# A change to a kernel

A Trainium2 kernel in Tile for eight cores. Each change is traced through the code before it is run; then its result is given, and at the end why.

## The inputs

From the reference program:

~~~python
D_MODEL = 1024
BATCH = 1
SEQ = 512
DEPTH = 2
N_MIXERS = 2
N_A_LAYERS = (DEPTH + 1) // 2
N_B_LAYERS = DEPTH // 2
CONV_KERNEL = 31
POOL_WINDOWS = (2, 4, 8, 16)
N_POOL_GROUPS = len(POOL_WINDOWS)
POOL_GROUP_DIM = D_MODEL // N_POOL_GROUPS
D_FF = ((8 * D_MODEL // 3 + 127) // 128) * 128
FFN_CONV_KERNEL = 3
RMS_EPS = 1e-6
LN_EPS = 1e-5
kernel_name = "hybrid_conformerconv_msnpool_convffn"
_drawn_inputs = setup_float32
def setup_float32(seed: int = 0) -> dict:
    key = jax.random.key(0)
    ks = jax.random.split(key, 24)
    f32 = jnp.float32
    D, G, Cg = D_MODEL, N_POOL_GROUPS, POOL_GROUP_DIM
    nrm = lambda k, shape, sc: jax.random.normal(k, shape, f32) * sc
    gain = lambda k, shape: 1.0 + 0.05 * jax.random.normal(k, shape, f32)
    return {
        "x": jax.random.normal(ks[0], (BATCH, SEQ, D), f32),
        "norm_mix": gain(ks[1], (DEPTH, D)),
        "norm_ffn": gain(ks[2], (DEPTH, D)),
        "conv_w_pw1": nrm(ks[3], (N_A_LAYERS, D, 2 * D), D ** -0.5),
        "conv_b_pw1": nrm(ks[4], (N_A_LAYERS, 2 * D), 0.02),
        "conv_w_dw": nrm(ks[5], (N_A_LAYERS, CONV_KERNEL, D), CONV_KERNEL ** -0.5),
        "conv_b_dw": nrm(ks[6], (N_A_LAYERS, D), 0.02),
        "conv_ln_g": gain(ks[7], (N_A_LAYERS, D)),
        "conv_ln_b": nrm(ks[8], (N_A_LAYERS, D), 0.02),
        "conv_w_pw2": nrm(ks[9], (N_A_LAYERS, D, D), D ** -0.5),
        "conv_b_pw2": nrm(ks[10], (N_A_LAYERS, D), 0.02),
        "pool_w": nrm(ks[11], (N_B_LAYERS, G, Cg, Cg), Cg ** -0.5),
        "pool_b": nrm(ks[12], (N_B_LAYERS, D), 0.02),
        "pool_scale": gain(ks[13], (N_B_LAYERS, D)),
        "ffn_w_up": nrm(ks[14], (DEPTH, D, 2 * D_FF), D ** -0.5),
        "ffn_w_dw": nrm(ks[15], (DEPTH, FFN_CONV_KERNEL, D_FF), FFN_CONV_KERNEL ** -0.5),
        "ffn_b_dw": nrm(ks[16], (DEPTH, D_FF), 0.02),
        "ffn_w_down": nrm(ks[17], (DEPTH, D_FF, D), D_FF ** -0.5),
        "final_norm": gain(ks[18], (D,)),
    }
def setup_float32(seed=0):
    import zlib
    import numpy as np
    out = dict(_drawn_inputs(seed))
    spreads = {}
    factors = {'conv_b_pw1': 4.253,
     'conv_ln_b': 5.035,
     'conv_b_pw2': 3.193,
     'pool_b': 4.289,
     'ffn_b_dw': 4.644}
    for name, (base, spread) in spreads.items():
        noise = np.random.default_rng([zlib.crc32(name.encode()), seed]).standard_normal(out[name].shape)
        drawn = base * np.exp(spread * noise) if base else spread * noise
        out[name] = __import__('jax').numpy.asarray(drawn.astype(out[name].dtype))
    for name, factor in factors.items():
        out[name] = (out[name] * factor).astype(out[name].dtype)
    return out
def setup_inputs():
    return {k: jnp.asarray(v).astype(jnp.bfloat16) for k, v in setup_float32(0).items()}
~~~

## The kernel

This version passes the check below.

~~~python
from concourse import mybir
import concourse.bass as bass
import ml_dtypes
import numpy as np
BF = mybir.dt.bfloat16
F32 = mybir.dt.float32
I32 = mybir.dt.int32
ALU = mybir.AluOpType
ACT = mybir.ActivationFunctionType
NCH = 2
D = 1024
S = 512
P = 128
KT = 8
FFC = 352
MT = [(0, 128), (128, 128), (256, 96)]
TW = S // NCH
TS = TW // 8
HALO = 16
RMS_EPS = 1e-6
LN_EPS = 1e-5
WINS = (2, 4, 8, 16)
ALL = ("core_a", "core_b", "hbm")
def input_shard_spec():
    return {
        "conv_w_dw": (None, None, ALL),
        "conv_b_dw": (None, ALL),
        "ffn_w_dw": (None, None, ALL),
        "ffn_b_dw": (None, ALL),
        "ffn_w_down": (None, ALL, None),
    }
def kernel(tc, ins, outs):
    nc = tc.nc
    out = outs[0]
    x = ins["x"]
    TT, TSC, STT = nc.vector.tensor_tensor, nc.vector.tensor_scalar, nc.vector.scalar_tensor_tensor
    MM = nc.tensor.matmul
    with (
        tc.manual_schedule(),
        tc.sbuf_pool(name="w", bufs=1) as wp,
        tc.sbuf_pool(name="a", bufs=1) as ap_,
        tc.sbuf_pool(name="t", bufs=2) as tp,
        tc.psum_pool(name="pu", bufs=3) as pu,
        tc.psum_pool(name="pd", bufs=2) as pd,
        tc.psum_pool(name="pc", bufs=1) as pc,
    ):
        NX = S // P
        xt = [wp.tile([P, D], BF, name=f"xt{j}") for j in range(NX)]
        for j in range(2):
            nc.sync.dma_start(out=xt[j][:], in_=x[0, j * P:(j + 1) * P, :])
        pa = wp.tile([P, P], BF, name="pa")
        nc.vector.memset(pa[:], 0.0)
        nc.scalar.dma_start(out=pa[0:16, :], in_=ins["norm_mix"].rearrange("l (k p) -> (l k) p", p=P))
        nc.scalar.dma_start(out=pa[16:47, :], in_=ins["conv_w_dw"][0])
        nc.scalar.dma_start(out=pa[47:48, :], in_=ins["conv_b_dw"][0:1, :])
        ident = wp.tile([P, P], BF, name="ident")
        nc.gpsimd.memset(ident[:], 1.0)
        nc.gpsimd.affine_select(out=ident[:], in_=ident[:], compare_op=ALU.is_equal, fill=0.0, base=0,
                                pattern=[[-1, P]], channel_multiplier=1)
        ones = wp.tile([P, P], BF, name="ones")
        nc.vector.memset(ones[:], 1.0 / D)
        half = wp.tile([P, P], F32, name="half")
        nc.vector.memset(half[:], 0.5)
        pb = wp.tile([P, P], BF, name="pb")
        nc.vector.memset(pb[:], 0.0)
        tiny = wp.tile([P, 1], F32, name="tiny")
        nc.vector.memset(tiny[:], 0.0)
        nc.scalar.activation(tiny[:], tiny[:], ACT.Tanh)
        eps = {}
        for e in (RMS_EPS, LN_EPS):
            b = np.float32(8 * e).astype(ml_dtypes.bfloat16)
            if float(b) > 8 * e:
                b = np.nextafter(b, ml_dtypes.bfloat16(0))
            a = np.nextafter(b, ml_dtypes.bfloat16(1))
            n = int(round(P * (8 * e - float(b)) / (float(a) - float(b))))
            t = wp.tile([P, 64], BF, name=f"eps{len(eps)}")
            nc.gpsimd.memset(t[:], float(b))
            if n:
                nc.gpsimd.memset(t[0:n, :], float(a))
            eps[e] = t
        pid = nc.partition_id()
        SYNC = mybir.DependencyInfo(mybir.DependencyClass.Sync, mybir.DependencyReason.DATA)
        w1 = wp.tile([P, KT, 2, P], BF, name="w1")
        for h in (1, 0):
            nc.sync.dma_start(
                out=w1[:, :, h, :],
                in_=ins["conv_w_pw1"][0, :, bass.ds(pid * P + h * D, P)].rearrange("(k p) e -> p k e", p=P))
        for j in range(2, NX):
            nc.sync.dma_start(out=xt[j][:], in_=x[0, j * P:(j + 1) * P, :])
        nc.sync.dma_start(out=pb[0:2, :], in_=ins["conv_b_pw1"][0].rearrange("(h e) -> h e", h=2)[:, bass.ds(pid * P, P)])
        r8 = lambda n: ins[n].rearrange("l (k p) -> (l k) p", p=P)
        for i, n in enumerate(["conv_ln_g", "conv_ln_b"]):
            nc.scalar.dma_start(out=pb[8 + 8 * i:16 + 8 * i, :], in_=r8(n))
        nc.scalar.dma_start(out=pb[24:40, :], in_=r8("norm_ffn"))
        fw = ins["ffn_w_dw"]
        fb = ins["ffn_b_dw"]
        for m, (m0, mw) in enumerate(MT):
            nc.scalar.dma_start(out=pb[64 + 8 * m:70 + 8 * m, 0:mw], in_=fw[:, :, m0:m0 + mw].rearrange("l t f -> (l t) f"))
            nc.scalar.dma_start(out=pb[70 + 8 * m:72 + 8 * m, 0:mw], in_=fb[:, m0:m0 + mw])
        for i, n in enumerate(["conv_b_pw2", "pool_b", "pool_scale"]):
            nc.scalar.dma_start(out=pb[40 + 8 * i:48 + 8 * i, :], in_=r8(n))
        w2 = wp.tile([P, KT, D], BF, name="w2")
        wup = [wp.tile([P, KT, 2, FFC], BF, name="wup0"), w2[:, :, 0:2 * FFC].rearrange("p k (h f) -> p k h f", h=2)]
        wdn = [wp.tile([P, 3, D], BF, name=f"wdn{l}") for l in range(2)]
        pw = wp.tile([P, 4, 2, 256], BF, name="pw")
        npw = wp.tile([P, 4, 2, 256], BF, name="npw")
        plsb = wp.tile([P, D], BF, name="plsb")
        gfb = wp.tile([P, 256], BF, name="gfb")
        queue = []
        def big(out_, in_):
            d = nc.sync.dma_start(out=out_, in_=in_)
            if len(queue) >= 2:
                tc.add_manual_dep(d.ins, queue[-2].ins.name, SYNC, reason="two weight loads in flight")
            queue.append(d)
        def load_w2():
            for i in range(4):
                big(w2[:, 2 * i:2 * i + 2, :], ins["conv_w_pw2"][0, 256 * i:256 * (i + 1), :].rearrange("(k p) e -> p k e", p=P))
        def load_up(l):
            for i in range(2):
                for h in range(2):
                    big(wup[l][:, 4 * i:4 * i + 4, h, :],
                        ins["ffn_w_up"][l, 512 * i:512 * (i + 1), bass.ds(pid * FFC + h * 2816, FFC)].rearrange("(k p) f -> p k f", p=P))
        def load_dn(l):
            big(wdn[l][:, 0:2, :], ins["ffn_w_down"][l, 0:256, :].rearrange("(k p) e -> p k e", p=P))
            big(wdn[l][0:96, 2, :], ins["ffn_w_down"][l, 256:352, :])
        def load_pool():
            big(pw[:], ins["pool_w"][0].rearrange("g (k p) e -> p g k e", p=P))
            big(plsb[:], ins["pool_scale"][0:1, :].partition_broadcast(P))
            for q in range(4):
                big(gfb[q * TS:(q + 1) * TS, :], ins["final_norm"][q * 256:(q + 1) * 256].unsqueeze(0).partition_broadcast(TS))
        load_w2()
        load_up(0)
        load_dn(0)
        load_pool()
        AB = [pc.tile([P, 512], F32, name=f"A{c}") for c in range(NCH)]
        def params(src, name):
            ps = pd.tile([P, P], BF, name="dn")
            nc.tensor.transpose(ps[:], src[:], ident[:])
            o = wp.tile([P, P], F32, name=name)
            nc.vector.tensor_copy(o[:], ps[:])
            return o
        prA = params(pa, "prA")
        gmix = [prA[:, 0:8], prA[:, 8:16]]
        wdw = prA[:, 16:47]
        bdw = prA[:, 47:48]
        diag = wp.tile([P, 31, P], BF, name="diag")
        def diags(k0, k1):
            nc.gpsimd.affine_select(out=diag[:, k0:k1, :], in_=wdw[:, k0:k1].unsqueeze(2).to_broadcast([P, k1 - k0, P]),
                                    compare_op=ALU.is_equal, fill=0.0, base=0,
                                    pattern=[[0, k1 - k0], [-1, P]], channel_multiplier=1)
        def bc(col, w):
            return col.unsqueeze(2).to_broadcast([P, KT, w])
        def bk(row, w, k=KT):
            return row.unsqueeze(1).to_broadcast([P, k, w])
        def sums(c, w):
            return AB[c][:, 0:KT * w].rearrange("p (k t) -> p k t", k=KT)
        MS = pc.tile([P, 8, 64], F32, name="ms")
        slots = []
        def stat(w):
            slots.append(w)
            return MS[:, len(slots) % 8, 0:w]
        def meansq(sq, w, e=None):
            ps = stat(w)
            if e:
                MM(ps, ones[:], eps[e][:, 0:w], start=True, stop=False)
            for k in range(KT):
                MM(ps, ones[:], sq[:, k, :], start=(k == 0 and not e), stop=(k == KT - 1))
            return ps
        def rsqrt(v, w):
            y = tp.tile([P, w], F32, name="ry")
            a = tp.tile([P, w], F32, name="ra")
            b = tp.tile([P, w], F32, name="rb")
            yield TSC(y[:].bitcast(I32), v.bitcast(I32), -0.5, float(0x5F3759DF), ALU.mult, ALU.add)
            yield TT(a[:], y[:], y[:], ALU.mult)
            yield TT(a[:], a[:], v, ALU.mult)
            yield TSC(b[:], a[:], 0.375, -1.25, ALU.mult, ALU.add)
            yield TT(b[:], b[:], a[:], ALU.mult)
            yield STT(y[:], b[:], 1.875, y[:], ALU.add, ALU.mult)
            return y
        def drain(gen):
            while True:
                try:
                    next(gen)
                except StopIteration as e:
                    return e.value
        XT = [ap_.tile([P, KT, TW], BF, name=f"XT{c}") for c in range(NCH)]
        ss = [wp.tile([P, 2], F32, name=f"ss{c}") for c in range(NCH)]
        sqd = wp.tile([P, D], BF, name="sqd")
        def xpose(c):
            for i in range(2):
                j = 2 * c + i
                ps = pd.tile([P, KT, P], BF, name="dn")
                for k in range(KT):
                    nc.tensor.transpose(ps[:, k, :], xt[j][:, k * P:(k + 1) * P], ident[:])
                nc.scalar.activation(sqd[:], xt[j][:], ACT.Square, scale=1.0 / 32, accum_out=ss[c][:, i:i + 1])
                nc.vector.tensor_copy(XT[c][:, :, i * P:(i + 1) * P], ps[:])
                yield 0.9, 0
            TSC(ss[c][:], ss[c][:], RMS_EPS, None, ALU.add)
        def rhalf(c, rs):
            dr = tp.tile([P, 2, P], F32, name="dr")
            ps = pd.tile([P, TW], F32, name="dn")[:]
            for i in range(2):
                TSC(dr[:, i, :], ident[:], rs[:, i:i + 1], None, ALU.mult)
            for i in range(2):
                MM(ps[:, i * P:(i + 1) * P], half[:], dr[:, i, :], start=True, stop=True)
            return ps
        diags(0, 8)
        xpg = xpose(0)
        for _ in xpg:
            pass
        steps = rsqrt(ss[0][:], 2)
        rs0 = None
        for k in range(KT):
            if k < 4:
                nc.gpsimd.tensor_scalar(w1[:, k + 4, 1, :], w1[:, k + 4, 1, :], gmix[0][:, k + 4:k + 5], None, ALU.mult)
                TSC(w1[:, k, 1, :], w1[:, k, 1, :], gmix[0][:, k:k + 1], None, ALU.mult)
            if rs0 is None:
                try:
                    next(steps)
                except StopIteration as e:
                    rs0 = e.value
        for k in range(KT):
            TSC(w1[:, k, 0, :], w1[:, k, 0, :], gmix[0][:, k:k + 1], None, ALU.mult)
        for k0 in (8, 16, 24):
            diags(k0, min(k0 + 8, 31))
        ub = ap_.tile([P, 30 + S], BF, name="ub")
        nc.vector.memset(ub[:, 0:30], 0.0)
        prB = params(pb, "prB")
        lng, lnb = [prB[:, 8 + 8 * i:16 + 8 * i] for i in range(2)]
        gffn = [prB[:, 24:32], prB[:, 32:40]]
        fdw = [[[prB[:, 64 + 8 * m + 3 * l + t:65 + 8 * m + 3 * l + t] for t in range(3)] for m in range(3)] for l in range(2)]
        fdb = [[prB[:, 70 + 8 * m + l:71 + 8 * m + l] for m in range(3)] for l in range(2)]
        b2h = wp.tile([P, KT], BF, name="b2h")
        nc.vector.tensor_copy(b2h[:], prB[:, 40:48])
        sbf = wp.tile([P, KT], F32, name="sbf")
        TT(sbf[:], prB[:, 48:56], prB[:, 56:64], ALU.mult)
        sbh = wp.tile([P, KT], BF, name="sbh")
        nc.vector.tensor_copy(sbh[:], sbf[:])
        sbl = wp.tile([P, KT], BF, name="sbl")
        TT(sbl[:], sbf[:], sbh[:], ALU.subtract)
        b1h = wp.tile([P, 2], F32, name="b1h")
        TSC(b1h[:], prB[:, 0:2], 0.5, None, ALU.mult)
        ict = wp.tile([P, 4, 2, 2 * TS], F32, name="ict")
        for g, w in enumerate(WINS):
            nc.gpsimd.memset(ict[:, g, :, :], 1.0 / w)
            for t in range(w - 1):
                nc.gpsimd.memset(ict[:, g, :, t:t + 1], 1.0 / (t + 1))
        ic0 = ap_.tile([P, 4, 2, TS], F32, name="ic0")
        ics = [ic0[:], ict[:, :, :, TS:]]
        acts = [ap_.tile([P, 3, 2 + S], BF, name=f"act{l}") for l in range(2)]
        for l in range(2):
            nc.gpsimd.memset(acts[l][:, :, 0:2], 0.0)
        SND = [ap_.tile([P, 9, KT, TS], BF, name=f"snd{c}") for c in range(NCH)]
        nc.gpsimd.memset(SND[0][:, 0, :, :], 0.0)
        NPC = 2
        MPP = KT // NPC
        U = [ap_.tile([P, 8, TS], BF, name=f"U_{c}") for c in range(NCH)]
        H1 = [[ap_.tile([P, 8, KT, TS], BF, name=f"H1_{l}_{c}") for c in range(NCH)] for l in range(2)]
        RCV = [[[ap_.tile([P, 8, MPP, TS], BF, name=f"rcv{l}_{c}_{q}") for q in range(NPC)]
                for c in range(NCH)] for l in range(2)]
        RCH = [[ap_.tile([P, 8, MPP, HALO], BF, name=f"rch{c}_{q}") for q in range(NPC)] for c in range(NCH)]
        XH = [ap_.tile([P, 9, KT, HALO], BF, name=f"xh_{c}") for c in range(NCH)]
        Y = [ap_.tile([P, 8, 256], BF, name=f"Y_{c}") for c in range(NCH)]
        allb = [t[:] for t in U + XH + H1[0] + H1[1] + Y] + [t[:] for l in RCV for c in l for t in c] + [t[:] for c in RCH for t in c]
        nsem = NCH * (1 + 1 + 1 + 2 * NPC + 1 + NPC + 1)
        with tc.collective(replica_groups=[list(range(8))], shared_outs=allb, sems=nsem) as cc:
            sems = list(cc.sems)
            def send(dst, src, **kw):
                s = sems.pop()
                inc = cc.remote_dma_broadcast_einops(dst, src, remote_sem=s, **kw)
                cc.wait_inc(s, inc, acquire=[dst])
            def allgather(dst, h):
                send(dst[:].rearrange("p r k t -> p r (k t)"), h[:].rearrange("p k t -> p (k t)"), repeat="R p f -> S p R f")
            done = set()
            def until(flag):
                while flag not in done:
                    yield 0, 0.1
            xown = [ap_.tile([P, KT, TS], BF, name=f"xown{c}") for c in range(NCH)]
            hi = {(1, c): ap_.tile([P, KT, HALO + TS], BF, name=f"x1h{c}") for c in range(NCH)}
            lo = {}
            for c in range(NCH):
                for i in (2, 3):
                    hi[i, c] = ap_.tile([P, KT, TS], BF, name=f"x{i}h{c}")
                for i in (1, 2, 3):
                    lo[i, c] = ap_.tile([P, KT, TS], BF, name=f"x{i}l{c}")
            def split(i, c, src):
                h = hi[i, c][:, :, HALO:] if i == 1 else hi[i, c][:]
                nc.scalar.copy(h, src)
                TT(lo[i, c][:], src, h, ALU.subtract)
            def norm(c, src, w, gain, name):
                sq = tp.tile([P, KT, w], BF, name="sq")
                nc.scalar.activation(sq[:], src, ACT.Square)
                hg = tp.tile([P, KT, w], F32, name="hg")
                TT(hg[:], src, bc(gain, w), ALU.mult)
                yield 0, 0.5
                ps = meansq(sq, w, RMS_EPS)
                yield 0.3, 0.2
                y = drain(rsqrt(ps, w))
                h = tp.tile([P, KT, w], BF, name=name)
                TT(h[:], hg[:], bk(y[:], w), ALU.mult)
                yield 0, 1.7
                return h
            def conv_a(c):
                if c:
                    yield 0, 2.0
                    yield from xpose(c)
                    yield 0, 1.0
                    rs = drain(rsqrt(ss[c][:], 2))
                    yield 0, 1.0
                else:
                    rs = rs0
                sw = {}
                for h in (1, 0):
                    pp = pu.tile([P, TW], F32, name="up")[:]
                    for k in range(KT):
                        MM(pp, w1[:, k, h, :], XT[c][:, k, :], start=(k == 0), stop=(k == KT - 1))
                    if h:
                        rh = rhalf(c, rs)
                    sw[h] = tp.tile([P, TW], F32, name=f"sw{h}")
                    nc.scalar.copy(sw[h][:], pp)
                    TT(sw[h][:], sw[h][:], rh, ALU.mult)
                    if h:
                        th = tp.tile([P, TW], F32, name="th")
                        nc.scalar.activation(th[:], sw[1][:], ACT.Tanh, bias=b1h[:, 1:2])
                        nc.gpsimd.tensor_scalar(th[:], th[:], 1.0, None, ALU.add)
                    yield 1.05, 0
                o = c * TW
                STT(ub[:, 30 + o:30 + o + TW], sw[0][:], b1h[:, 0:1], th[:], ALU.add, ALU.mult)
                nc.gpsimd.tensor_copy(xown[c][:], XT[c][:, :, bass.ds(pid * TS, TS)])
                if c == 0:
                    nc.gpsimd.tensor_copy(ic0[:], ict[:, :, :, bass.ds((pid + 7) // 8 * TS, TS)])
                yield 0, 1.3
                pv = pu.tile([P, TW], F32, name="up")[:]
                for k in range(31):
                    MM(pv, diag[:, k, :], ub[:, o + k:o + k + TW], start=(k == 0), stop=(k == 30))
                    if k % 8 == 7:
                        yield 1.05, 0
                v = tp.tile([P, TW], BF, name="v")
                nc.scalar.activation(v[:], pv, ACT.Identity, bias=bdw)
                done.add(("conv", c))
                yield 0.9, 0.4
                send(U[c][:], v[:].rearrange("p (s t) -> p s t", s=8), rearrange="R p S t -> S p R t")
            def conv_b(c):
                yield 0, 1.3
                u = U[c]
                mean = meansq(u, TS)
                yield 0.25, 0.2
                dl = tp.tile([P, KT, TS], F32, name="dl")
                TT(dl[:], u[:], bk(mean, TS), ALU.subtract)
                po = sums(c, TS)
                MM(po, ident[:], xown[c][:], start=True, stop=False)
                MM(po, ident[:], bc(b2h[:], TS), start=False, stop=False)
                yield 0.35, 0.2
                sq = tp.tile([P, KT, TS], BF, name="sq")
                nc.scalar.activation(sq[:], dl[:], ACT.Square)
                TT(dl[:], dl[:], bc(lng, TS), ALU.mult)
                yield 0, 0.45
                ps = meansq(sq, TS, LN_EPS)
                yield 0.3, 0.2
                r = drain(rsqrt(ps, TS))
                TT(dl[:], dl[:], bk(r[:], TS), ALU.mult)
                TT(dl[:], dl[:], bc(lnb, TS), ALU.add)
                yield 0, 2.1
                vv = tp.tile([P, KT, TS], BF, name="vv")
                nc.scalar.activation(vv[:], dl[:], ACT.Silu)
                yield 0, 0.4
                for m in range(KT):
                    for k in range(KT):
                        MM(po[:, m, :], w2[:, k, m * P:(m + 1) * P], vv[:, k, :], start=False, stop=(m == KT - 1 and k == KT - 1))
                yield 1.75, 0.1
                h = yield from norm(c, po, TS, gffn[0], "h")
                allgather(H1[0][c], h)
                split(1, c, po)
                yield 0, 0.8
                send(XH[c][:, 1:9, :, :].rearrange("p r k t -> p r (k t)"), hi[1, c][:, :, TS:], repeat="R p k t -> S p R (k t)")
                if c == 0:
                    nc.gpsimd.memset(XH[c][:, 0, :, :], 0.0)
                else:
                    yield from until(("xh", 0))
                    nc.gpsimd.tensor_copy(XH[c][:, 0, :, :], XH[c - 1][:, 8, :, :])
                nc.gpsimd.tensor_copy(hi[1, c][:, :, 0:HALO], XH[c][:, bass.ds(pid, 1), :, :].squeeze(1))
                done.add(("xh", c))
                if c == NCH - 1:
                    load_up(1)
                    load_dn(1)
                yield 0, 1.4
            def fold_pool():
                yield 0, 27.0
                for k in range(2):
                    TT(pw[:, :, k, :], pw[:, :, k, :], plsb[:].rearrange("p (g e) -> p g e", g=4), ALU.mult)
                    yield 0, 2.0
                TSC(npw[:], pw[:], -1.0, None, ALU.mult)
            def ffn(l, c):
                if c:
                    yield from until(("up", l, c - 1))
                H = H1[l][c]
                act = acts[l]
                hid = tp.tile([P, 3, TW], BF, name="hid")
                o = 2 + c * TW
                def up(m, h):
                    m0, mw = MT[m]
                    pp = pu.tile([P, TW], F32, name="up")
                    for k in range(KT):
                        MM(pp[0:mw, :], wup[l][:, k, h, m0:m0 + mw], H[:, :, k, :], start=(k == 0), stop=(k == KT - 1))
                    return pp
                sgs = []
                for m, (m0, mw) in enumerate(MT):
                    pA = up(m, 0)
                    yield 1.05, 0
                    nc.scalar.activation(act[0:mw, m, o:o + TW], pA[0:mw, :], ACT.Identity)
                    t0 = tp.tile([P, TW], F32, name=f"t0{m}")
                    nc.scalar.activation(t0[0:mw, :], pA[0:mw, :], ACT.Identity, bias=fdb[l][m][0:mw], scale=fdw[l][m][2][0:mw])
                    STT(t0[0:mw, :], act[0:mw, m, o - 1:o - 1 + TW], fdw[l][m][1][0:mw], t0[0:mw, :], ALU.mult, ALU.add)
                    STT(t0[0:mw, :], act[0:mw, m, o - 2:o - 2 + TW], fdw[l][m][0][0:mw], t0[0:mw, :], ALU.mult, ALU.add)
                    sgs.append((t0, tp.tile([P, TW], F32, name=f"sg{m}")))
                for m, (m0, mw) in enumerate(MT):
                    t0, sg = sgs[m]
                    nc.scalar.activation(sg[0:mw, :], t0[0:mw, :], ACT.Silu)
                    pG = up(m, 1)
                    yield 1.05, 0
                    TT(hid[0:mw, m, :], pG[0:mw, :], sg[0:mw, :], ALU.mult)
                done.add(("up", l, c))
                if l and c == 0:
                    yield from until(("snd", 1))
                snd = SND[c]
                if l == 0 and c:
                    yield from until(("snd", 0))
                    nc.gpsimd.tensor_copy(snd[:, 0, :, HALO:], SND[c - 1][:, 8, :, HALO:])
                pq = {}
                def down(i, ks):
                    if i not in pq:
                        pq[i] = pd.tile([P, 2, TW], F32, name="dn") if i < 2 else pu.tile([P, 2, TW], F32, name="up")
                    for j in range(2):
                        for k in ks:
                            mw = MT[k][1]
                            MM(pq[i][:, j, :], wdn[l][0:mw, k, (2 * i + j) * P:(2 * i + j + 1) * P], hid[0:mw, k, :],
                               start=(k == 0 and j == 0), stop=(k == 2 and j == 1))
                for i in range(3):
                    down(i, (0, 1))
                    yield 0.55, 0
                for i in range(4):
                    down(i, (2,) if i < 3 else (0, 1, 2))
                    dst = snd[:, 1:9, 2 * i:2 * i + 2, :]
                    src = pq[i][:].rearrange("p m (s t) -> p s m t", s=8)
                    if i % 2 == 0:
                        nc.scalar.copy(dst, src)
                    else:
                        nc.scalar.copy(dst[:, :, 0, :], src[:, :, 0, :])
                        nc.vector.tensor_copy(dst[:, :, 1, :], src[:, :, 1, :])
                    yield (0.27, 0) if i < 3 else (0.8, 0)
                    if i % 2:
                        q = i // 2
                        ms = slice(q * MPP, (q + 1) * MPP)
                        if i == 3:
                            yield 0, 0.4
                        send(RCV[l][c][q][:], snd[:, 1:9, ms, :], rearrange="R p S m w -> S p R m w")
                        if l == 0:
                            sh = tp.tile([P, 8, MPP, HALO], BF, name="sh")
                            nc.gpsimd.tensor_copy(sh[:], snd[:, 0:8, ms, HALO:])
                            send(RCH[c][q][:], sh[:], rearrange="R p S m w -> S p R m w")
                if l == 0:
                    done.add(("snd", c))
            def reduce(l, c):
                W = TS + (HALO if l == 0 else 0)
                A = sums(c, W)
                i = 1 if l == 0 else 3
                MM(A, ident[:], hi[i, c][:], start=True, stop=False)
                MM(A[:, :, W - TS:], ident[:], lo[i, c][:], start=False, stop=False)
                yield 0.35, 1.2
                for q in range(NPC):
                    ks = slice(q * MPP, (q + 1) * MPP)
                    for r in range(8):
                        MM(A[:, ks, W - TS:], ident[:], RCV[l][c][q][:, r, :, :], start=False, stop=(l == 1 and q == NPC - 1 and r == 7))
                    yield 0.5, 0
                if l == 0:
                    for q in range(NPC):
                        ks = slice(q * MPP, (q + 1) * MPP)
                        for r in range(8):
                            MM(A[:, ks, 0:HALO], ident[:], RCH[c][q][:, r, :, :], start=False, stop=(q == NPC - 1 and r == 7))
                    yield 0.5, 0
                return A
            def pool_mix(c):
                yield from until(("xh", c))
                A = yield from reduce(0, c)
                hp = yield from norm(c, A, TS + HALO, gmix[1], "hp")
                split(2, c, A[:, :, HALO:])
                Sm = pu.tile([P, KT, TS], F32, name="up")[:]
                for g, w in enumerate(WINS):
                    for j in range(w):
                        MM(Sm[:, 2 * g:2 * g + 2, :], ident[:], hp[:, 2 * g:2 * g + 2, HALO - j:HALO - j + TS],
                           start=(g == 0 and j == 0), stop=(g == 3 and j == w - 1))
                pin = tp.tile([P, KT, TS], BF, name="pin")
                TT(pin[:].rearrange("p (g k) t -> p g k t", k=2), Sm.rearrange("p (g k) t -> p g k t", k=2), ics[c], ALU.mult)
                po = sums(c, TS)
                MM(po, ident[:], hi[2, c][:], start=True, stop=False)
                MM(po, ident[:], lo[2, c][:], start=False, stop=False)
                MM(po, ident[:], bc(sbh[:], TS), start=False, stop=False)
                MM(po, ident[:], bc(sbl[:], TS), start=False, stop=False)
                pwv = lambda t, m, k: t[:, m // 2, k, (m % 2) * P:(m % 2 + 1) * P]
                for m in range(KT):
                    for k in range(2):
                        MM(po[:, m, :], pwv(npw, m, k), hp[:, m // 2 * 2 + k, HALO:], start=False, stop=False)
                yield 1.9, 0.1
                for m in range(KT):
                    for k in range(2):
                        MM(po[:, m, :], pwv(pw, m, k), pin[:, m // 2 * 2 + k, :], start=False, stop=(m == KT - 1 and k == 1))
                yield 0.45, 0.1
                h = yield from norm(c, po, TS, gffn[1], "h")
                allgather(H1[1][c], h)
                split(3, c, po)
                yield 0, 2.1
            def final(c):
                A = yield from reduce(1, c)
                sq = tp.tile([P, KT, TS], BF, name="sq")
                nc.scalar.activation(sq[:], A, ACT.Square)
                xf = tp.tile([P, KT, TS], BF, name="xf")
                nc.vector.tensor_copy(xf[:], A)
                yield 0, 0.5
                ps = stat(1)
                MM(ps, ones[:], eps[RMS_EPS][:, 0:1], start=True, stop=False)
                for k in range(KT):
                    for q in range(4):
                        MM(ps[q * TS:(q + 1) * TS, :], sq[:, k, :], ones[:, 0:1], start=False, stop=(k == KT - 1))
                pt = pu.tile([P, 2, P], BF, name="up")
                for k in range(KT):
                    q = k // 2
                    nc.tensor.transpose(pt[q * TS:(q + 1) * TS, k % 2, :], xf[:, k, :], ident[:])
                yield 0.6, 0
                r = drain(rsqrt(ps, 1))
                yt = tp.tile([P, 256], BF, name="yt")
                STT(yt[:], pt[:].rearrange("t k p -> t (k p)"), r[:], gfb[:], ALU.mult, ALU.mult)
                yield 0, 1.6
                send(Y[c][:], yt[:], repeat="R t d -> S t R d")
                yield 0, 2.0
                for q in range(4):
                    eng = nc.sync if q % 2 == 0 else nc.scalar
                    eng.dma_start(
                        out=out[0, c * TW:(c + 1) * TW, q * 256:(q + 1) * 256].rearrange("(r t) d -> t r d", r=8),
                        in_=Y[c][q * TS:(q + 1) * TS, :, :])
            def chain(c):
                yield from conv_a(c)
                yield from conv_b(c)
                yield from ffn(0, c)
                yield from pool_mix(c)
                yield from ffn(1, c)
                yield from final(c)
            live = [[0.0, c, chain(c)] for c in range(NCH)] + [[0.0, NCH, fold_pool()]]
            t = 0.0
            while live:
                ready = [g for g in live if g[0] <= t + 1e-9]
                if not ready:
                    t = min(g[0] for g in live)
                    continue
                g = min(ready, key=lambda g: g[1])
                try:
                    cost, lat = next(g[2])
                    t += cost
                    g[0] = t + lat
                except StopIteration:
                    live.remove(g)
~~~

## The check

Each version is built for the chip and then run in the instruction-level simulator with its race detector on. The run must end, and the outputs must be finite and agree with the reference within bounds. A version can fail by a data race, a semaphore race, a deadlock, NaN or inf, wrong values, a read of memory that it has not written, or a refusal by the build. The simulator fills memory that was never written with NaN and refuses most reads of bytes that still belong to an earlier tile. Tile gives a tile its slot at its first write; tiles of one tag take their slots in the order in which the code first writes them, while other ready work may be reordered; a deadlock over slots is found when the kernel is built. The race detector takes semaphore waits and drains, with what follows from them, as order. Queue order serves between TensorE's matmuls and transposes, except in the row-tile case below; on another engine it does not order a compute instruction's write after an earlier compute instruction's read, whatever the distance. It also counts as data races, when nothing orders them, two engines on one PSUM bank and 32-partition quadrant, reads included; two matmuls from different row tiles of one tiling mode into one bank and quadrant; and two Pool instructions in which different Q7 cores both read or both write the same 16 partitions, the cores being counted from each operand's start partition. A wait on an engine's compute instruction covers its earlier compute instructions. Most reads of SBUF or PSUM bytes last written under another tensor's name are refused, padding included.

## Change 1, to the kernel above

~~~diff
--- before.py
+++ after.py
@@ -390,6 +390,7 @@
                     TT(pw[:, :, k, :], pw[:, :, k, :], plsb[:].rearrange("p (g e) -> p g e", g=4), ALU.mult)
                     yield 0, 2.0
                 TSC(npw[:], pw[:], -1.0, None, ALU.mult)
+                done.add("fold")
             def ffn(l, c):
                 if c:
                     yield from until(("up", l, c - 1))
@@ -481,6 +482,7 @@
                 return A
             def pool_mix(c):
                 yield from until(("xh", c))
+                yield from until("fold")
                 A = yield from reduce(0, c)
                 hp = yield from norm(c, A, TS + HALO, gmix[1], "hp")
                 split(2, c, A[:, :, HALO:])
@@ -537,13 +539,14 @@
                     eng.dma_start(
                         out=out[0, c * TW:(c + 1) * TW, q * 256:(q + 1) * 256].rearrange("(r t) d -> t r d", r=8),
                         in_=Y[c][q * TS:(q + 1) * TS, :, :])
+            rank = {}
             def chain(c):
-                yield from conv_a(c)
-                yield from conv_b(c)
-                yield from ffn(0, c)
-                yield from pool_mix(c)
-                yield from ffn(1, c)
-                yield from final(c)
+                for i, stage in enumerate((conv_a(c), conv_b(c), ffn(0, c), pool_mix(c), ffn(1, c), final(c))):
+                    rank[c] = (i in (0, 2, 4), i, c)
+                    yield from stage
+            rank[NCH] = (False, 9, 0)
+            for c in range(NCH):
+                rank[c] = (True, 0, c)
             live = [[0.0, c, chain(c)] for c in range(NCH)] + [[0.0, NCH, fold_pool()]]
             t = 0.0
             while live:
@@ -551,7 +554,7 @@
                 if not ready:
                     t = min(g[0] for g in live)
                     continue
-                g = min(ready, key=lambda g: g[1])
+                g = min(ready, key=lambda g: rank[g[1]])
                 try:
                     cost, lat = next(g[2])
                     t += cost
~~~

### Trace

1. The hunks in order.
 - `fold_pool` gains `done.add("fold")` after the write of `npw`. It touches only the Python set.
 - `pool_mix` gains `yield from until("fold")` before `reduce(0, c)`. It moves the emission of that stage's reads of `pw`, `npw`, `AB[c]`, `hi`, `lo`, `RCV`, `RCH`.
 - `chain` becomes a loop over six stage generators and sets `rank[c] = (i in (0, 2, 4), i, c)`. `rank[NCH] = (False, 9, 0)`; chains start at `(True, 0, c)`.
 - The selector uses `rank[g[1]]` in place of `g[1]`. This alters the program order of everything both chains emit: tags `up` (3 slots), `dn` (2), the `tp` tags (2), banks A0, A1, ms, and the order of `sems.pop()`.
 No instruction, shape, operand or tile is added, so space and operand legality stand as they were.

2. The Python itself. The six generators are made eagerly, but a generator body runs only at `next`. `rank[c]` is set before `yield from stage`. Every key is a (bool, int, int) tuple, and False sorts first, so conv_b, pool_mix and final precede fold, and fold precedes conv_a and ffn. `fold_pool` holds `g[1] = NCH`, which has a rank. Can an `until` loop spin for ever at high rank? It yields `0, 0.1`, which puts its ready time past t, so others run. Closed.

3. First trips by hand. At t=0 fold goes first and sleeps to 27. Chain 0 runs h=1 (t=1.05), h=0 (2.1), then the STT into `ub`, and sleeps to 3.4. Chain 1 takes its `yield 0, 2.0` at t=2.1 and sleeps to 4.1. Chain 0 emits its taps from 3.4 to 7.45. Chain 1 transposes to 9.25 and emits its own matmuls from about 11.45.
 Question: does chain 1 read `ub[:, 256 + k ...]` before chain 0 wrote columns 256 to 285? Chain 0 wrote `ub[:, 30:286]` at t=2.1 and chain 1's taps begin near 14.85. Closed.

4. Chain 0's conv_b starts at 8.35 and outranks conv_a(1). It reaches the `w2` matmuls at 15.9, the norm at 18.7, and `done.add(("xh", 0))` at 23.45. Chain 1 ends conv_a near 21.35. conv_b(1) runs beside ffn(0,0), which starts at 24.85.

5. Does `load_up(1)` overwrite `w2` (`wup[1]` is a view of it) before conv_b(0) has read it? The load sits in conv_b(1) after `yield from until(("xh", 0))`, set at the end of conv_b(0), and after conv_b(1)'s own matmuls. All reads of `w2` are emitted first.
 Opposite question: can ffn(1,0) read `wup[1]` before the load is emitted? No flag guards that. By hand conv_b(1) reads `w2` near 28.0, enters norm at 30.8, splits near 35 and emits the loads near 36. ffn(0,0) still has its downs near 34 and ends near 37, after which pool_mix(0) needs more than ten units. ffn(1,0) follows well past 45. conv_b(1) also outranks ffn(0,0). Closed on these numbers.

6. Fold. It wakes at 27, above any True stage, and runs at about 26.95 to 28.0, about 29.75, and about 32, where `npw` is written and the flag set. pool_mix(0) starts near 37, finds the flag, and its matmuls on `pw` and `npw` come later in program order. The new guard makes the order independent of the timings.

7. `dn` slots. `down` keeps pq[0] and pq[1] open across yields, since the k=2 matmuls come after the three `down(i, (0, 1))`. Any other first write to a `dn` tile emitted in that window would wait on PE for a copy that itself waits for later PE matmuls: a cycle. Who else writes `dn`? Inside the chains, `xpose` and `rhalf`, both in conv_a, and the other `down`.
 conv_a(1) is over at 21.35, before ffn(0,0) begins at 24.85. ffn(0,1) waits for `("snd", 0)` before its downs. ffn(1,0) waits for `("snd", 1)`. ffn(1,1) starts only after `("up", 1, 0)`, and ffn(1,0) then keeps rank (True,4,0) against (True,4,1); its down yields have latency 0, so it stays ready until pq[3] is copied. The single `yield 0, 0.4` at i=3 comes after all copies. conv_b, pool_mix and final write no `dn`. Closed.

8. `up` slots, three. An ffn has one open tile at a yield (pA, pG or pq[2]). The chain beside it adds at most one: another ffn's tile, or `pt` in final, open across `yield 0.6, 0`. `Sm` is written and read by the `pin` TT in the same segment. pq[3] begins after the copies of pq[2] are emitted. Peak is two open plus one being opened. No cycle.

9. `tp` tags, two slots each. `sq`, `hg`, `dl` and `h` have one open per chain, and there are two chains. `ry` for chain 1 is held from 10.45 to 11.45 while conv_b(0) has not reached its first `rsqrt` (12.5). `hid`, `t0` and `sg` can be open for ffn(0,1) and ffn(1,0) together, which is two; ffn(0,0) has finished by then. Closed.

10. PSUM accumulation. Each `meansq` group in the ms bank opens and stops without a yield, so no second group's start can fall inside it. The Trainium skill's PSUM page says that a start clears bits over the bank but not data, so finished slots survive. Eight slots rotate, and each chain has one unread slot at most. A0 and A1 belong to one chain each and are used in unchanged order within it; their groups stay open across yields, but no other group enters those banks. Same-bank reads by other engines fall under Tile's bank tracking.

11. Shared buffers between chunks. `acts[l]` halos: ffn(l,1) waits for `("up", l, 0)`. `SND[0]` row 8 is copied by ffn(0,1) after `("snd", 0)`, and ffn(1,0) overwrites it only after `("snd", 1)`. `XH[0]` row 8 is guarded by `("xh", 0)`. `ic0` is written in conv_a(0), far before pool_mix(0).

12. Collectives. Each destination (`U`, `H1`, `XH`, `RCV`, `RCH`, `Y`) is sent once, with its own semaphore. The count 2·(1+1+1+4+1+2+1)=22 is unchanged. Timings are Python constants without `pid`, so all eight cores emit the same order and pop the same semaphore for the same send. One shared linear order leaves no cross-core cycle.

13. Weighing. No fault was met. The riskiest access is ffn(1,0)'s read of `wup[1]`, unguarded by a flag, closed by conv_b(1) emitting `load_up(1)` near 36 against a read past 45. Next is the `dn` window, closed by `until(("snd", 0))`, `until(("snd", 1))` and conv_a(1) ending early. The forecast is a pass.

Verdict before the run: it passes the check (chance of passing: 90 in 100).

### Result

The version passed the check.

## Why change 1 passed

A near version read memory that it had not written, or went out of bounds:

~~~text
concourse.bass_interp.WorkerFailure: Worker process crashed during simulation: 1 (exit code 1), 2 (exit code 1), 3 (exit code 1), 4 (exit code 1), 5 (exit code 1), 6 (exit code 1), 7 (exit code 1), 8 (exit code 1)
Worker 1 raised RuntimeError: Attempt to read data for sbuf tensor npw_173 (id: 24) accessed memory that's uninitialized
(The other workers' errors are in this exception's `raised`, and on stderr.)
~~~

From that version to this one:

~~~diff
--- before.py
+++ after.py
@@ -391,4 +391,5 @@
                     yield 0, 2.0
                 TSC(npw[:], pw[:], -1.0, None, ALU.mult)
+                done.add("fold")
             def ffn(l, c):
                 if c:
@@ -482,4 +483,5 @@
             def pool_mix(c):
                 yield from until(("xh", c))
+                yield from until("fold")
                 A = yield from reduce(0, c)
                 hp = yield from norm(c, A, TS + HALO, gmix[1], "hp")
@@ -543,5 +545,5 @@
                     rank[c] = (i in (0, 2, 4), i, c)
                     yield from stage
-            rank[NCH] = (True, 9, 0)
+            rank[NCH] = (False, 9, 0)
             for c in range(NCH):
                 rank[c] = (True, 0, c)
~~~

The place most easily broken is the read of `npw` in `pool_mix`: `MM(po[:, m, :], pwv(npw, m, k), ...)`. Its only writer is `TSC(npw[:], pw[:], -1.0, None, ALU.mult)` at the end of `fold_pool`. The program order of the two is set by the Python scheduler, and Tile can order a read only behind a write that was emitted earlier.

In the near version `rank[NCH] = (True, 9, 0)` put the fold behind every `(True, 0..4, c)` stage and every False stage, and `pool_mix` waited only for `("xh", c)`. The fold could then be picked too late; the matmuls on `npw` were emitted before the TSC, and the run stopped with "sbuf tensor npw_173 ... accessed memory that's uninitialized".

Here three lines differ: two are added and one is changed. `done.add("fold")` stands after the TSC, and `yield from until("fold")` stands before `reduce(0, c)`, so no pass through `pool_mix` can emit a read of `npw` or of the scaled `pw` before the fold is emitted, whatever the costs. `rank[NCH] = (False, 9, 0)` also puts the fold ahead of conv_a and ffn stages. The flag alone fixes the order; the rank only makes the wait short. The rule comes from the code and the message.

On a chip. No chip run of this version is shown, and a pass in the simulator leaves that open.

The trace in hindsight. The forecast was right, and step 6 decided it: the flag makes the order of `npw` independent of the timings. Its times for the fold are too early: at 28.0 conv_b(1), with rank (False,1,1), goes first, so by the printed costs the fold first runs at 29.75 and writes `npw` near 34.3, still before pool_mix(0).

Step 9 holds in "have one open per chain" for `sq`, `hg`, `dl` and `h`: in conv_b the first `sq` is finished by its `meansq` before `norm` opens the next, and `dl` has no second user in the chain.

Step 13 ranks `wup[1]` as the riskiest read, which is fair for this version, where the flag closes the read of `npw`; the near run shows what happened to that read without the flag and with the low rank. The doubt about `wup[1]` rests on hand-run times only; the pass settles it for this schedule. The `dn` and `up` counts in steps 7 and 8 likewise ended without a deadlock in the build.

To carry over. When emission order is chosen by a priority among generators, check each tile written by one generator and read by another for a flag set after the write and awaited before the read, since a rank or a modelled delay alone does not fix that order.
